# A change to a kernel

A Trainium2 kernel in Tile. Each change is traced through the code before it is run; then its result is given, and at the end why.

## The inputs

From the reference program:

~~~python
D_MODEL = 1024
BATCH = 1
SEQ = 256
DEPTH = 2
GRID_W = 64
CTX_LEN = 256
SSM_GROUP_CH = 16
SSM_GROUPS = 16
SSM_WIDTH = SSM_GROUPS * SSM_GROUP_CH
SSM_STATE = 64
DT_MIN = 0.001
DT_MAX = 0.1
FNET_GROUPS = 4
FNET_GROUP_CH = 64
FNET_WIDTH = FNET_GROUPS * FNET_GROUP_CH
NA_HEADS = 8
NA_HEAD_DIM = 64
NA_WIDTH = NA_HEADS * NA_HEAD_DIM
WIN_ROWS = 8
WIN_COLS = 16
ROPE_THETA = 10000.0
N_BRANCH = 3
D_FF = 2816
N_MOD = 9
LN_EPS = 1e-6
DN_ALPHA = (2 * DEPTH) ** 0.25
DN_BETA = (8 * DEPTH) ** -0.25
COL_SSM = 0
COL_K = COL_SSM + SSM_WIDTH
COL_V = COL_K + NA_WIDTH
COL_CTX_END = COL_V + NA_WIDTH
COL_FNET = COL_CTX_END
COL_Q = COL_FNET + FNET_WIDTH
COL_GATE = COL_Q + NA_WIDTH
W_IN = COL_GATE + N_BRANCH * D_MODEL
kernel_name = 'hybrid_s5_fnet_natten_macaron_deepnorm'
~~~

The reference program's inputs, by name, type and shape:

~~~text
x: float32 [1, 256, 1024]
c: float32 [1, 1024]
ctx: float32 [1, 256, 1024]
c_ctx: float32 [1024]
w_mod: float32 [2, 1024, 9216]
b_mod: float32 [2, 9216]
ln_g: float32 [2, 3, 1024]
ln_b: float32 [2, 3, 1024]
ffn_w_gate: float32 [2, 2, 1024, 2816]
ffn_w_up: float32 [2, 2, 1024, 2816]
ffn_w_down: float32 [2, 2, 2816, 1024]
w_in: float32 [2, 1024, 5120]
ssm_log_dt: float32 [2, 2, 16]
ssm_a_re: float32 [2, 2, 16, 64]
ssm_a_im: float32 [2, 2, 16, 64]
ssm_b_re: float32 [2, 2, 16, 64, 16]
ssm_b_im: float32 [2, 2, 16, 64, 16]
ssm_c_re: float32 [2, 2, 16, 16, 64]
ssm_c_im: float32 [2, 2, 16, 16, 64]
ssm_d: float32 [2, 256]
ssm_w_glu: float32 [2, 256, 256]
ssm_b_glu: float32 [2, 256]
na_rpb: float32 [2, 8, 15, 31]
w_br_ssm: float32 [2, 256, 1024]
w_br_fnet: float32 [2, 256, 1024]
w_br_na: float32 [2, 512, 1024]
w_out: float32 [2, 1024, 1024]
~~~

## The kernel

This version passes the check below. Parts that the changes do not touch are left out, as marked.

~~~python
from contextlib import ExitStack
import numpy as np
import concourse.bass as bass
import concourse.tile as tile
from concourse import mybir
from concourse.masks import make_identity
F32 = mybir.dt.float32
F32R = mybir.dt.float32r
I32 = mybir.dt.int32
AF = mybir.ActivationFunctionType
OP = mybir.AluOpType
D = 1024
DFF = 2816
NFF = DFF // 128
DEPTH = 2
KT = 8
# ... lines 17 to 20 left out
Z_PR, Z_PI, Z_T, Z_F, Z_RHO, ZN = 0, 36, 72, 200, 208, 212
class Kernel:
    def __init__(self, tc, ctx, I, out):
        self.tc, self.nc, self.I, self.out = tc, tc.nc, I, out
        E = ctx.enter_context
        P = lambda **k: E(tc.tile_pool(**k))
        self.const = P(name="const", bufs=1)
        self.wraw = P(name="wraw", bufs=3)
        self.whl = P(name="whl", bufs=4)
        self.sm = P(name="sm", bufs=6)
        self.dram = P(name="dram", bufs=1, space=bass.MemoryType.DRAM)
    def pool(self, es, name):
        return es.enter_context(self.tc.tile_pool(name=name, bufs=1, reuse_waits="tile"))
    def psum(self, es, **n):
        for k, b in n.items():
            setattr(self, "ps" + k, es.enter_context(self.tc.tile_pool(
                name="ps" + k, bufs=b, space=bass.MemoryType.PSUM, reuse_waits="tile")))
    def chunk(self, ap, n=2048):
        nc = self.nc
        res = []
        for o in range(0, n, 1024):
            m = min(1024, n - o)
            raw = self.wraw.tile([128, 1024], F32, name="raw", tag="raw")
            nc.sync.dma_start(raw[:, :m], ap[:, o:o + m])
# ... lines 45 to 51 stand in the diff
        mm = self.nc.tensor.matmul
        mm(ps, a[0], b[0], start=start, stop=False)
        mm(ps, a[0], b[1], start=False, stop=False)
        mm(ps, a[1], b[0], start=False, stop=stop)
    def setup(self):
        nc, I, C = self.nc, self.I, self.const
        self.h = C.tile([128, 4, D], F32, name="h")
        nc.scalar.dma_start(self.h[:, 0:2], I["hx"][:, 0:2])
# ... lines 60 to 65 stand in the diff
        nc.sync.dma_start(cr, I["cT"])
        self.cT = C.tile([128, KT, 32], F32, name="cTs")
        nc.scalar.activation(self.cT, cr, AF.Silu)
        self.bmT = C.tile([128, DEPTH, 72], F32, name="bmT")
        nc.sync.dma_start(self.bmT, I["b_modT"])
        self.modT = C.tile([128, 48, 2], F32, name="modT", bufs=2)
        self.modT = {0: self.modT}
        self.uhi = C.tile([128, KT, 512], F32R, name="uhi")
# ... lines 74 to 79 stand in the diff
            self.modT[l] = self.const.tile([128, 48, 2], F32, name="modT", tag="modT", bufs=2)
        ps = self.psd.tile([128, 512], F32, name="pm", tag="d")
        for r in range(2):
            for hf in range(2):
                w = self.wmp.tile([128, 2, 512], F32, name="wm", tag="wm", bufs=2)
                nc.sync.dma_start(w, I["w_mod"][l, n, r, :, 2 * hf:2 * hf + 2])
                for j in range(2):
                    q = 2 * hf + j
# ... lines 88 to 90 left out
        nc.scalar.copy(sb, ps)
        i, half = divmod(n, 2)
        if i % 3 != 2:
            pt = self.psd.tile([128, 4, 128], F32, name="pmt", tag="d")
            for j in range(4):
                nc.tensor.transpose(pt[:, j], sb[:, 128 * j:128 * j + 128], self.ident)
            red = self.sm.tile([128, 4, 2], F32, name="mred", tag="mred", bufs=2)
            nc.vector.tensor_reduce(red, pt.rearrange("p j (q r) -> p j r q", q=4)[:, :, 0:2, :],
                                    axis=mybir.AxisListType.X, op=OP.add)
            slot = 8 * (i - i // 3) + 4 * half
            b = self.bmT[:, l, 4 * n:4 * n + 4, None].to_broadcast([128, 4, 2])
            nc.vector.scalar_tensor_tensor(self.modT[l][:, slot:slot + 4], red, 1.0 if i % 3 == 1 else 0.0, b,
                                           op0=OP.add, op1=OP.add)
        else:
            p2 = self.psd.tile([128, 512], F32, name="pm2", tag="d")
            nc.tensor.matmul(p2[:2], self.sel, sb, start=True, stop=True)
            br = self.sm.tile([2, 512], F32, name="br", tag="br", bufs=1)
# ... lines 108 to 112 left out
            if (l, i) not in self.gdram:
                self.gdram[l, i] = self.dram.tile([2, D], F32, name=f"gd{l}{i}")
            nc.sync.dma_start(self.gdram[l, i][:, 512 * half:512 * half + 512], row)
    def bn(self, tt, ch):
        if ch == 0 or tt not in self.bst:
            self.bst[tt] = self.sm.tile([128, 2, 6], F32, name="bst", tag="bst")
        self.nc.vector.bn_stats(self.bst[tt][:, ch], self.h[:, tt, 512 * ch:512 * ch + 512])
    def rsqrt(self, var, scale):
# ... lines 121 to 123 left out
        nc.vector.tensor_scalar(v[:, 0:1], var, scale, LN_EPS, op0=OP.mult, op1=OP.add)
        nc.vector.tensor_scalar(yi, v[:, 0:1].bitcast(I32), 1, None, op0=OP.arith_shift_right)
        nc.vector.tensor_scalar(yi, yi, -1.0, float(0x5F3759DF), op0=OP.mult, op1=OP.add)
        nc.vector.tensor_scalar(v[:, 1:2], v[:, 0:1], -0.5, None, op0=OP.mult)
        for _ in range(3):
            nc.vector.scalar_tensor_tensor(v[:, 3:4], y, v[:, 1:2], y, op0=OP.mult, op1=OP.mult)
            nc.vector.scalar_tensor_tensor(y, v[:, 3:4], 1.5, y, op0=OP.add, op1=OP.mult)
        return y
    def row_stats(self, tt):
        mv = self.sm.tile([128, 2], F32, name="mv", tag="mv")
        self.nc.vector.bn_aggr(mv, self.bst.pop(tt))
        return mv[:, 0:1], self.rsqrt(mv[:, 1:2], 1.0)
    def modulate(self, pool, l, slot, tt, nmu, rs):
# ... lines 137 to 140 left out
        nc.scalar.activation(xn, self.h[:, tt], AF.Identity, bias=nb, scale=rs)
        s = TT_S[tt]
        cs = slice(128 * tt, 128 * tt + 128)
        for g in range(2):
            pt = self.psd.tile([128, 4, 128], F32, name="put", tag="d")
            for j in range(4):
                nc.tensor.transpose(pt[:, j], xn[:, 128 * (4 * g + j):128 * (4 * g + j) + 128], self.ident)
            v = pool.tile([128, 4, 128], F32, name="uv", tag="uv", bufs=2)
            for j in range(4):
                k = 4 * g + j
                sh = self.modT[l][:, 8 * slot + k, s:s + 1]
# ... lines 152 to 159 stand in the diff
        for s in streams:
            t = pool.tile([128, D], F32, name=f"gbc{s}", tag=f"gbc{s}", bufs=1)
            nc.sync.dma_start(t, self.gdram[l, gate][s:s + 1, :].to_broadcast([128, D]))
# ... lines 163 to 168 left out
    def evac(self, pool, nrm, tt, ch, ps, first, final):
        nc = self.nc
        cs = slice(512 * ch, 512 * ch + 512)
        t = pool.tile([128, 512], F32, name="ev", tag="ev", bufs=2)
        nc.vector.tensor_mul(t, ps, nrm[TT_S[tt]][:, cs])
        hh = self.h[:, tt, cs]
        if first:
            nc.vector.scalar_tensor_tensor(hh, hh, ALPHA, t, op0=OP.mult, op1=OP.add)
        else:
            nc.vector.tensor_add(hh, hh, t)
        if final:
            self.bn(tt, ch)
    def boundary(self, pool, nrm, tt, nxt):
        nc, sm = self.nc, self.sm
        h = self.h[:, tt]
        mu, rs = self.row_stats(tt)
# ... lines 185 to 187 left out
        nc.vector.scalar_tensor_tensor(h, xn, rs, nrm["b"], op0=OP.mult, op1=OP.add, accum_out=q[:, 0:1])
        if nxt is None:
            nc.sync.dma_start(self.out[128 * tt:128 * tt + 128], h)
# ... lines 191 to 193 left out
        self.modulate(pool, nxt[0], nxt[1], tt, q[:, 1:2], self.rsqrt(q[:, 2:3], 1.0 / D))
    def ffn(self, l, f, tiles, nxt, mid, fill):
        tc, nc, I = self.tc, self.nc, self.I
        T = 128 * len(tiles)
# ... lines 198 to 200 left out
        with ExitStack() as es:
            pool = self.wmp = self.pool(es, f"ffn{l}{f}")
            self.psum(es, g=4, d=4)
            nrm = None
            for fh in range(2):
                gt = []
                m = 0
                while m < 11:
# ... lines 209 to 211 left out
                    if mid and (fh or m > 3):
                        self.mod_chunk(*mid.pop(0))
                if nrm is None:
                    nrm = self.load_norm(pool, l, ni, gate, sorted({TT_S[t] for t in tiles}))
                for ch in range(2):
# ... lines 217 to 219 left out
                    ws = {}
                    def step(k, t):
                        i = tiles.index(t)
                        hi, lo = ws[k]
                        self.mm3(ps[t], (gt[k][:, 0, 128 * i:128 * i + 128], gt[k][:, 1, 128 * i:128 * i + 128]),
                                 (hi, lo), start=k == 0, stop=k == 10)
                    for k0, n in groups:
                        w = self.chunk(I["w_dn"][l, f, fh, ch, :, k0:k0 + n].rearrange("p k c -> p (k c)"), 512 * n)
                        for j in range(n):
                            hi, lo = w[j // 2]
                            o = 512 * (j % 2)
                            ws[k0 + j] = (hi[:, o:o + 512], lo[:, o:o + 512])
                        if not last or k0 == 0:
                            for k in range(k0, k0 + n):
                                for t in tiles:
                                    step(k, t)
                    if last:
                        for part in (tiles[:2], tiles[2:]):
                            for t in part:
                                for k in range(3, 11):
                                    step(k, t)
# ... lines 241 to 247 left out
    def gate_up(self, pool, l, f, ff, n, T):
        nc = self.nc
        gt, W, PS = [], [], []
        for i in range(n):
            W.append(self.chunk(self.I["w_gu"][l, f, ff + i]))
# ... lines 253 to 258 stand in the diff
                    for j in range(4):
                        k = 4 * kh + j
                        u = (self.uhi[:, k, a:b], self.ulo[:, k, a:b])
                        for i in range(2):
# ... lines 263 to 268 stand in the diff
            g32 = pool.tile([128, 512], F32, name="g32", tag="g32", bufs=2)
            nc.vector.tensor_mul(g32[:, :T], sg[:, :T], pu[:, :T])
            gg = pool.tile([128, 2, 512], F32R, name="gT", tag="gT", bufs=11)
            nc.scalar.copy(gg[:, 0, :T], g32[:, :T])
            nc.vector.tensor_sub(gg[:, 1, :T], g32[:, :T], gg[:, 0, :T].bitcast(F32))
            gt.append(gg)
        return gt
    def exp_acc(self, W, out, x):
        V = self.nc.vector
        MAGIC = 12582912.0
        t, k, r, p = W("xt"), W("xk"), W("xr"), W("xp")
        V.tensor_scalar(t, x, -170.0, 170.0, op0=OP.max, op1=OP.min)
        V.tensor_scalar(k, t, 1.4426950408889634, MAGIC, op0=OP.mult, op1=OP.add)
        V.tensor_scalar(k, k, MAGIC, None, op0=OP.subtract)
        V.scalar_tensor_tensor(r, k, -0.693359375, t, op0=OP.mult, op1=OP.add)
        V.scalar_tensor_tensor(r, k, 2.12194440e-4, r, op0=OP.mult, op1=OP.add)
        c = [1.0, 1 / 2, 1 / 6, 1 / 24, 1 / 120, 1 / 720, 1 / 5040]
        V.tensor_scalar(p, r, c[6], None, op0=OP.mult)
        for i in range(5, -1, -1):
            V.scalar_tensor_tensor(p, p, c[i], r, op0=OP.add, op1=OP.mult)
        V.tensor_scalar(p, p, 1.0, None, op0=OP.add)
        V.tensor_scalar(t, k, 0.5, MAGIC, op0=OP.mult, op1=OP.add)
        V.tensor_scalar(t, t, MAGIC, None, op0=OP.subtract)
        V.tensor_sub(k, k, t)
        for e in (t, k):
            b = W("xb", I32)
            V.tensor_scalar(b, e, 127.0, 8388608.0, op0=OP.add, op1=OP.mult)
            V.tensor_mul(p, p, b.bitcast(F32))
        V.tensor_copy(out, p)
    def sincos(self, W, sn, cs, x):
        V = self.nc.vector
        MAGIC = 12582912.0
        k, r, q = W("tk"), W("tr"), W("tq")
        V.tensor_scalar(k, x, 0.15915494309189535, MAGIC, op0=OP.mult, op1=OP.add)
        V.tensor_scalar(k, k, MAGIC, None, op0=OP.subtract)
# ... lines 304 to 307 left out
        V.scalar_tensor_tensor(r, k, -c1, x, op0=OP.mult, op1=OP.add)
        V.scalar_tensor_tensor(r, k, -c2, r, op0=OP.mult, op1=OP.add)
        V.scalar_tensor_tensor(r, k, -c3, r, op0=OP.mult, op1=OP.add)
        V.tensor_scalar(r, r, 0.5, None, op0=OP.mult)
        V.tensor_mul(q, r, r)
        fact = [1.0]
        for i in range(1, 15):
            fact.append(fact[-1] * i)
        a, b = W("ta"), W("tb")
        V.tensor_scalar(a, q, 1 / fact[13], None, op0=OP.mult)
        V.tensor_scalar(b, q, 1 / fact[14] * -1, None, op0=OP.mult)
        for i in range(5, 0, -1):
            sg = -1.0 if i % 2 else 1.0
            V.scalar_tensor_tensor(a, a, sg / fact[2 * i + 1], q, op0=OP.add, op1=OP.mult)
        for i in range(6, 0, -1):
            sg = -1.0 if i % 2 else 1.0
            V.scalar_tensor_tensor(b, b, sg / fact[2 * i], q, op0=OP.add, op1=OP.mult)
        V.scalar_tensor_tensor(a, a, 1.0, r, op0=OP.add, op1=OP.mult)
        V.tensor_scalar(b, b, 1.0, None, op0=OP.add)
        V.scalar_tensor_tensor(sn, a, 2.0, b, op0=OP.mult, op1=OP.mult)
        V.tensor_mul(a, a, a)
        V.tensor_scalar(cs, a, -2.0, 1.0, op0=OP.mult, op1=OP.add)
    def zoh(self):
        nc, I = self.nc, self.I
        V = nc.vector
        self.zd = self.dram.tile([DEPTH, 8, 128, ZN], F32, name="zd")
        with ExitStack() as es:
            pool = self.pool(es, "zoh")
            n = 32 * DEPTH
            def W(name, dt=F32, shape=(n,)):
                return pool.tile([128, *shape], dt, name=name, tag=name, bufs=1)
# ... lines 339 to 350 left out
            pr, pi = W("pr", shape=(9, n)), W("pi", shape=(9, n))
# ... lines 352 to 368 left out
            rho = W("rho")
            V.tensor_mul(rho, mag, mag)
            V.tensor_mul(rho, rho, rho)
            V.tensor_mul(rho, rho, rho)
            f = W("f", shape=(2, n))
            den = W("den")
# ... lines 375 to 377 left out
            V.tensor_scalar(u, pr[:, 1], -1.0, None, op0=OP.add)
# ... lines 379 to 389 left out
            for nm in ("t1", "t2"):
                T[nm] = W(nm + "c", shape=(8, n)), W(nm + "s", shape=(8, n))
                V.memset(T[nm][0][:, 0], 1.0)
                V.memset(T[nm][1][:, 0], 0.0)
            def square():
# ... lines 395 to 401 left out
                V.tensor_scalar(t, t, -0.5, 1.5, op0=OP.mult, op1=OP.add)
# ... lines 403 to 410 left out
            pk = W("pk", shape=(DEPTH, 8, ZN))
            for src, off, signed in ((pr, Z_PR, 0), (pi, Z_PI, 1)):
# ... lines 413 to 415 left out
                for l in range(DEPTH):
                    for e in range(4):
                        s_ = sv[:, :, l, :, e].rearrange("p j w -> p w j")
                        V.tensor_copy(pk[:, l, :, off + 9 * e:off + 9 * e + 9], s_ if e < 2 else s_[:, :, ::-1])
            V.tensor_scalar(f[:, 1], f[:, 1], sgn, None, op0=OP.mult)
            for l in range(DEPTH):
                ls = slice(32 * l, 32 * l + 32)
                by_unit = lambda z: z[:, ls].rearrange("p (w e) -> p w e", w=8)
                for i, (nm, j) in enumerate((("t1", 0), ("t1", 1), ("t2", 0), ("t2", 1))):
                    src = T[nm][j]
                    if j and not l:
                        V.tensor_scalar(src, src, sgn, None, op0=OP.mult)
                    for a_ in range(8):
                        V.tensor_copy(pk[:, l, :, Z_T + 32 * i + a_:Z_T + 32 * i + 32:8], by_unit(src[:, a_]))
                V.tensor_copy(pk[:, l, :, Z_F:Z_F + 4], by_unit(f[:, 0]))
                V.tensor_copy(pk[:, l, :, Z_F + 4:Z_F + 8], by_unit(f[:, 1]))
                V.tensor_copy(pk[:, l, :, Z_RHO:Z_RHO + 4], by_unit(rho))
                nc.sync.dma_start(self.zd[l].rearrange("u p z -> p u z"), pk[:, l])
    def ssm_start(self, l, pool):
        nc, I = self.nc, self.I
        self.nsg = pool.tile([128, 1], F32, name="nsg")
        nc.sync.dma_start(self.nsg, I["nsgn"])
        self.msk = pool.tile([128, 64], F32, name="msk")
        nc.gpsimd.memset(self.msk, 1.0)
        nc.gpsimd.memset(self.msk[:, 0:1], 0.0)
        self.dd = pool.tile([16, 16, 16], F32, name="dd")
# ... lines 442 to 451 stand in the diff
        nc.sync.dma_start(Z, self.zd[l, u])
# ... lines 453 to 459 stand in the diff
        G.tensor_add(bb[:, 0], bb[:, 0], bt)
        G.tensor_mul(bb[:, 1], prm[:, 1], fr)
        G.tensor_mul(bt, prm[:, 0], fi)
        G.tensor_sub(bb[:, 1], bb[:, 1], bt)
        G.tensor_scalar(prm[:, 2:4], prm[:, 2:4], self.nsg, None, op0=OP.mult)
        pw = [Z[:, o:o + 36].rearrange("p (c j) -> p c j", j=9)[:, :, :, None]
              .to_broadcast([128, 4, 9, 16]) for o in (Z_PR, Z_PI)]
        wbs, ca, tm = T("wbs", [128, 4, 9, 16]), T("ca", [128, 4, 9, 16], 2), T("tm", [128, 4, 9, 16])
        for dst, a, b in ((wbs, bb[:, 0], bb[:, 1]), (ca, prm[:, 2], prm[:, 3])):
            x = lambda z: z[:, :, None, :].to_broadcast([128, 4, 9, 16])
            G.tensor_mul(dst, pw[0], x(a))
# ... lines 471 to 478 stand in the diff
        G.tensor_mul(tab[:, 0], t1[0], t2[0])
        G.tensor_mul(tx, t1[1], t2[1])
        G.tensor_sub(tab[:, 0], tab[:, 0], tx)
        G.tensor_mul(tab[:, 1], t1[0], t2[1])
        G.tensor_mul(tx, t1[1], t2[0])
        G.tensor_add(tab[:, 1], tab[:, 1], tx)
# ... lines 485 to 518 stand in the diff
        V.tensor_mul(x2[lo], ts[hi], pv[hi])
# ... lines 520 to 535 stand in the diff
            mm(py[:NR, g], U[:, g, :NR], mt[:, g], start=True, stop=False)
            mm(py[:NR, g], H[:, g, :NR], ca[:, g, 1:9], start=False, stop=False)
            mm(py[:NR, g], H[:, 2 + g, :NR], ca[:, 2 + g, 0:8], start=False, stop=True)
# ... lines 539 to 544 stand in the diff
        a = pool.tile([64, 1024], F32, name="ga", tag="ga", bufs=1)[:NR]
        nc.scalar.activation(a, x, AF.Square)
        nc.vector.tensor_scalar(a, a, 0.044715, 1.0, op0=OP.mult, op1=OP.add)
# ... lines 548 to 553 stand in the diff
        nc.scalar.activation(yg.rearrange("p (n t) -> p t n", t=8), pt[:, :, :NR], AF.Copy, scale=0.5)
    def glu(self, l, pool, yS, T):
        nc, I = self.nc, self.I
        w = pool.tile([128, 2, 256], F32, name="wglu", tag="p", bufs=3)
        nc.sync.dma_start(w, I["w_glu"][l])
        b = pool.tile([128, 2], F32, name="bglu")
        nc.sync.dma_start(b, I["b_glu"][l])
        nc.vector.tensor_scalar(b, b, 0.5, None, op0=OP.mult)
        pz = [self.pss.tile([128, 512], F32, name="psz", tag="s") for m in range(2)]
        for m in range(2):
            for k in range(2):
                nc.tensor.matmul(pz[m][:, :T], w[:, k, 128 * m:128 * m + 128], yS[:, k, :T],
                                 start=k == 0, stop=k == 1)
        for m in range(2):
            th = pool.tile([128, 512], F32, name="gth", tag="p", bufs=3)
            nc.scalar.activation(th[:, :T], pz[m][:, :T], AF.Tanh, bias=b[:, m:m + 1], scale=0.5)
            nc.vector.scalar_tensor_tensor(yS[:, m, :T], th[:, :T], 1.0, yS[:, m, :T], op0=OP.add, op1=OP.mult)
    def fnet(self, l, pool, zf, yF, T):
        nc, I = self.nc, self.I
        cs = pool.tile([128, 256], F32, name="dft64")
        nc.sync.dma_start(cs, I["dft64"])
        big = pool.tile([128, 2, 2, 256], F32, name="dft256", tag="PT", bufs=2)
        nc.sync.dma_start(big, I["dft256"])
        for s in range(T // 256):
            A = pool.tile([128, 2, 2, 2, 128], F32, name="fA", tag="PT", bufs=2)
            for t in range(2):
                pa = self.psa.tile([128, 2, 256], F32, name="psf", tag="a")
                for c in range(2):
# ... lines 582 to 593 stand in the diff
        nc.tensor.matmul(pp[:, :256], self.perm, src, start=True, stop=True)
        t = pool.tile([128, 256], F32, name="rt", tag="rt", bufs=1)
        nc.gpsimd.tensor_mul(t, src, self.rcos)
        nc.vector.tensor_mul(dst, pp[:, :256], self.rsin)
        nc.vector.tensor_add(dst, dst, t)
    def softmax_x(self, l, pool, h, qt, kr, qr):
        nc, I = self.nc, self.I
        V, sm = nc.vector, self.sm
        b = 64 * (h % 2)
        ps = self.psa.tile([128, 512], F32, name="pss_", tag="a")
        nc.tensor.matmul(ps, qr[b:b + 64, 128 * qt:128 * qt + 128], kr[b:b + 64], start=True, stop=True)
# ... lines 605 to 619 left out
    def softmax_c(self, pool, h, kr, qr):
        nc, V = self.nc, self.nc.vector
        b = 64 * (h % 2)
        ps = self.psa.tile([128, 2, 256], F32, name="psc_", tag="a")
        for qt in range(2):
            o = 256 + 128 * qt
            nc.tensor.matmul(ps[:, qt], qr[b:b + 64, o:o + 128], kr[b:b + 64, 256:], start=True, stop=True)
# ... lines 627 to 638 left out
    def transpose_p(self, pool, p, dst):
        nc = self.nc
        pt = self.psa.tile([128, 4, 128], F32, name="ppt", tag="a")
# ... lines 642 to 649 stand in the diff
        PT, PC, P = {}, {}, {}
        def first(j):
            hh, i = jobs[j]
            h = 2 * pair + hh
            P[j] = self.softmax_x(l, pool, h, i, kr, qr) if i < 2 else self.softmax_c(pool, h, kr, qr)
        def second(j):
            hh, i = jobs[j]
            if i < 2:
                if i == 0:
                    PT[hh] = pool.tile([128, 4, 256], F32, name="PT", tag="PT", bufs=2)
                self.transpose_p(pool, P[j], PT[hh][:, :, 128 * i:128 * i + 128])
            else:
                PC[hh] = pool.tile([128, 2, 256], F32, name="PC", tag="PC", bufs=1)
                self.transpose_p(pool, P[j], PC[hh].rearrange("p k (q c) -> p q k c", q=2))
        po = {}
        def pv(hh):
            b, c = 64 * hh, 128 * pair + 64 * hh
            if not po:
                po[0] = self.psa.tile([128, 512], F32, name="po", tag="a")
            parts = [(0, PT[hh], 4)] + ([(256, PC[hh], 2)] if T == 512 else [])
            for o, q, n in parts:
                for k in range(n):
                    nc.tensor.matmul(po[0][b:b + 64, o:o + 256], v[:, 4 - n + k, c:c + 64], q[:, k],
# ... lines 673 to 787 stand in the diff
                with ExitStack() as e2:
                    pool = self.wmp = self.pool(e2, f"m4{l}")
                    nrm = self.load_norm(pool, l, 1, 5, sorted({TT_S[t] for t in tiles}))
                    for ch in range(2):
                        w = [x for i in range(2) for x in self.chunk(I["w_out"][l, ch, i])]
                        ps = {t: self.psd.tile([128, 512], F32, name="pd", tag="d") for t in tiles}
                        def step_(k, t):
                            hi, lo = w[k // 2]
                            o = 512 * (k % 2)
                            ts = slice(128 * t, 128 * t + 128)
                            self.mm3(ps[t], (yT[:, 0, k, ts], yT[:, 1, k, ts]),
                                     (hi[:, o:o + 512], lo[:, o:o + 512]), start=k == 0, stop=k == 7)
                        if ch == 0:
                            for k in range(KT):
# ... lines 802 to 805 left out
                        else:
                            for t in tiles:
                                step_(0, t)
                            for t in tiles:
                                for k in range(1, KT):
# ... lines 811 to 815 left out
    def merge(self, l, pool, ys, yT, T, stationary):
        nc, I = self.nc, self.I
        yS, yF, yN = ys
        bh = pool.tile([128, 2, 8, 512], F32R, name="bh")
        for j in range(8):
            src = (yS[:, j] if j < 2 else yF[:, j - 2] if j < 4 else yN[:, j - 4])[:, :T]
            sc = 0.5 if j < 2 else 1.0
            nc.scalar.activation(bh[:, 0, j, :T], src, AF.Copy, scale=sc)
# ... lines 824 to 841 stand in the diff
                ps = self.psd.tile([128, 512], F32, name="pdb", tag="d")
                for j in range(j0, j1):
                    hi, lo = wb[j // 4]
                    o = 256 * (j % 4) + 128 * (d % 2)
                    self.mm3(ps[:, :T], (hi[:, o:o + 128], lo[:, o:o + 128]),
                             (bh[:, 0, j, :T], bh[:, 1, j, :T]), start=j == j0, stop=j == j1 - 1)
                nc.vector.scalar_tensor_tensor((t if b else y)[:, :T], th[:, b, :T], 1.0, ps[:, :T],
                                               op0=OP.add, op1=OP.mult)
                if b:
                    nc.vector.tensor_add(y[:, :T], y[:, :T], t[:, :T])
            nc.scalar.activation(yT[:, 0, d, :T], y[:, :T], AF.Copy, scale=0.5)
            nc.vector.scalar_tensor_tensor(yT[:, 1, d, :T], y[:, :T], 0.5, yT[:, 0, d, :T].bitcast(F32),
                                           op0=OP.mult, op1=OP.subtract)
    def run(self):
        self.setup()
        with ExitStack() as es:
            self.psum(es, d=4)
            pool = self.wmp = self.pool(es, "in")
# ... lines 860 to 884 left out
def host(inp):
# ... lines 886 to 890 left out
    cT = np.zeros((128, KT, 32), np.float32)
    cT[:, :, 0] = f("c")[0].reshape(KT, 128).T
    cT[:, :, 1] = f("c_ctx").reshape(KT, 128).T
# ... lines 894 to 907 left out
    w = f("w_in")
    cols = [np.arange(0, 256), np.arange(1280, 1536), np.arange(768, 1024), np.arange(1024, 1280)]
    for p in range(4):
        cols.append(np.concatenate([256 + 128 * p + np.arange(128), 1536 + 128 * p + np.arange(128)]))
    gates = [2048 + b * D + d * 128 + np.arange(128) for d in range(KT) for b in range(3)]
# ... lines 913 to 930 left out
    br, bi = (cols32(f("ssm_b_" + x)).transpose(0, 2, 1, 3) for x in ("re", "im"))
# ... lines 932 to 970 left out
    I = {n: nc.dram_tensor("in_" + n, a.shape, mybir.dt.from_np(a.dtype), kind="ExternalInput").ap()
         for n, a in arrays.items()}
# ... lines 973 to 977 left out
~~~

## The check

Each version is built for the chip and then run in the instruction-level simulator with its race detector on. The run must end, and the outputs must be finite and agree with the reference within bounds. A version can fail by a data race, a semaphore race, a deadlock, NaN or inf, wrong values, a read of memory that it has not written, or a refusal by the build. The simulator fills memory that was never written with NaN and refuses most reads of bytes that still belong to an earlier tile. Tile gives a tile its slot at its first write; tiles of one tag take their slots in the order in which the code first writes them, while other ready work may be reordered; a deadlock over slots is found when the kernel is built.

## Change 1, to the kernel above

~~~diff
--- before.py
+++ after.py
@@ -45,7 +45,9 @@
             hi = self.whl.tile([128, 1024], F32R, name="whi", tag="whi")
             lo = self.whl.tile([128, 1024], F32R, name="wlo", tag="wlo")
             nc.scalar.copy(hi[:, :m], raw[:, :m])
-            nc.vector.tensor_sub(lo[:, :m], raw[:, :m], hi[:, :m].bitcast(F32))
+            self.nlo += 1
+            e = nc.gpsimd if self.pool_lo and self.nlo % self.pool_lo == 0 else nc.vector
+            e.tensor_sub(lo[:, :m], raw[:, :m], hi[:, :m].bitcast(F32))
             res.append((hi, lo))
         return res
     def mm3(self, ps, a, b, start, stop):
@@ -60,6 +62,7 @@
         nc.scalar.dma_start(self.h[:, 2:4], I["hx"][:, 2:4])
         self.ident = C.tile([128, 128], F32, name="ident")
         make_identity(nc, self.ident)
+        self.gates = {}
         self.sel = C.tile([128, 2], F32, name="sel")
         nc.sync.dma_start(self.sel, I["sel"])
         cr = self.const.tile([128, KT, 32], F32, name="cr")
@@ -74,6 +77,8 @@
         self.ulo = C.tile([128, KT, 512], F32R, name="ulo")
         self.gdram = {}
         self.bst = {}
+        self.lag, self.gw = (3, 2, 1), {}
+        self.nlo, self.pool_lo = 0, 4
     def mod_chunk(self, l, n):
         nc, I = self.nc, self.I
         if l not in self.modT:
@@ -152,8 +157,8 @@
                 sc = self.modT[l][:, 8 * slot + 8 + k, s:s + 1]
                 nc.scalar.activation(v[:, j], pt[:, j], AF.Identity, bias=sh, scale=sc)
             ks = slice(4 * g, 4 * g + 4)
-            nc.vector.tensor_copy(self.uhi[:, ks, cs], v)
-            nc.vector.tensor_sub(self.ulo[:, ks, cs], v, self.uhi[:, ks, cs].bitcast(F32))
+            nc.scalar.copy(self.uhi[:, ks, cs], v)
+            nc.gpsimd.tensor_sub(self.ulo[:, ks, cs], v, self.uhi[:, ks, cs].bitcast(F32))
     def load_norm(self, pool, l, i, gate, streams):
         nc, I = self.nc, self.I
         r = {}
@@ -253,6 +258,9 @@
             PS.append([self.psg.tile([128, 512], F32, name="p" + x, tag="g") for x in "gu"])
         parts = [(0, T)] if n == 1 else [(0, T // 2), (T // 2, T)]
         for a, b in parts:
+            pr = ExitStack()
+            if n == 2 and a == 0:
+                pr.enter_context(self.tc.high_priority(offset=600))
             for c in range(n):
                 for kh in range(2):
                     hi, lo = W[c][kh]
@@ -263,6 +271,7 @@
                             o = 512 * i + 128 * j
                             self.mm3(PS[c][i][:, a:b], (hi[:, o:o + 128], lo[:, o:o + 128]), u,
                                      start=k == 0, stop=k == 7)
+            pr.close()
         for pg, pu in PS:
             sg = pool.tile([128, 512], F32, name="sg", tag="sg", bufs=2)
             nc.scalar.activation(sg[:, :T], pg[:, :T], AF.Silu)
@@ -442,10 +451,10 @@
         dr = pool.tile([16, 16, 16], F32, name="dr", tag="x1", bufs=1)
         nc.sync.dma_start(dr.rearrange("p g c -> p (g c)"), I["ssm_d"][l:l + 1].to_broadcast([16, 256]))
         nc.gpsimd.tensor_mul(self.dd, dr, self.ident[:16, None, :16].to_broadcast([16, 16, 16]))
-    def ssm_unit(self, l, pool, u, Zs, yh, NR):
+    def ssm_prep(self, l, pool, u):
         nc, I = self.nc, self.I
-        G, V = nc.gpsimd, nc.vector
-        T = lambda nm, shape, bufs=1, dt=F32: pool.tile(shape, dt, name=nm, tag=nm, bufs=bufs)
+        G = nc.gpsimd
+        T = lambda nm, shape, bufs=1: pool.tile(shape, F32, name=nm, tag=nm, bufs=bufs)
         prm = T("sprm", [128, 4, 4, 16], 2)
         nc.sync.dma_start(prm, I["ssm_bc"][l, u])
         Z = T("zk", [128, ZN], 2)
@@ -453,7 +462,7 @@
         col = lambda off: Z[:, off:off + 4]
         fr = col(Z_F)[:, :, None].to_broadcast([128, 4, 16])
         fi = col(Z_F + 4)[:, :, None].to_broadcast([128, 4, 16])
-        bb = T("bb", [128, 2, 4, 16])
+        bb = T("bb", [128, 2, 4, 16], 2)
         bt = T("bt", [128, 4, 16])
         G.tensor_mul(bb[:, 0], prm[:, 0], fr)
         G.tensor_mul(bt, prm[:, 1], fi)
@@ -471,8 +480,7 @@
             G.tensor_mul(tm, pw[1], x(b))
             G.tensor_add(dst, dst, tm)
         tab = T("tab", [128, 2, 4, 8, 8])
-        tt_ = [Z[:, Z_T + 32 * i:Z_T + 32 * i + 32].rearrange("p (c a) -> p c a", a=8)
-               for i in range(4)]
+        tt_ = [Z[:, Z_T + 32 * i:Z_T + 32 * i + 32].rearrange("p (c a) -> p c a", a=8) for i in range(4)]
         t1 = [z[:, :, :, None].to_broadcast([128, 4, 8, 8]) for z in tt_[:2]]
         t2 = [z[:, :, None, :].to_broadcast([128, 4, 8, 8]) for z in tt_[2:]]
         tx = tm.rearrange("p c j k -> p (c j k)")[:, :256].rearrange("p (c a b) -> p c a b", c=4, a=8)
@@ -485,34 +493,49 @@
         rho = T("rho", [128, 4, 64])
         G.tensor_mul(rho, col(Z_RHO)[:, :, None].to_broadcast([128, 4, 64]),
                      self.msk[:, None, :].to_broadcast([128, 4, 64]))
+        H = T("H", [128, 4, 64], 2)
+        G.memset(H[:, 0:2, 32:33], 0.0)
+        G.memset(H[:, 2:4, 63:64], 0.0)
+        return dict(bb=bb, wbs=wbs, ca=ca, tab=tab, rho=rho, H=H)
+    def ssm_s1(self, l, pool, u, q):
+        nc = self.nc
+        T = lambda nm, shape, bufs=1: pool.tile(shape, F32, name=nm, tag=nm, bufs=bufs)
         pt = self.pss.tile([128, 4, 128], F32, name="pst", tag="s")
         for c in range(4):
-            nc.tensor.transpose(pt[:, c], wbs[:, c, c // 2:c // 2 + 8].rearrange("p s c -> p (s c)"), self.ident)
-        wb = T("wb", [128, 4, 128])
+            nc.tensor.transpose(pt[:, c], q["wbs"][:, c, c // 2:c // 2 + 8].rearrange("p s c -> p (s c)"),
+                                self.ident)
+        wb = q["wb"] = T("wb", [128, 4, 128])
         nc.scalar.copy(wb, pt)
         pk = self.pss.tile([16, 4, 8, 16], F32, name="psk", tag="s")
         for c in range(4):
-            nc.tensor.matmul(pk[:, c], bb[:, 0, c], ca[:, c, c // 2:c // 2 + 8], start=True, stop=True)
+            nc.tensor.matmul(pk[:, c], q["bb"][:, 0, c], q["ca"][:, c, c // 2:c // 2 + 8], start=True, stop=True)
         kk = T("kk", [16, 2, 15, 16])
         nc.scalar.copy(kk[:, :, 0:8], pk[:, 2:4])
         nc.scalar.copy(kk[:, :, 8:15], pk[:, 0:2, 1:8])
-        V.tensor_add(kk[:, :, 7], kk[:, :, 7], pk[:, 0:2, 0])
-        G.tensor_add(kk[:, :, 7], kk[:, :, 7], self.dd[:, 2 * u:2 * u + 2])
-        mt = T("mt", [128, 2, 128], 2)
-        for s in range(8):
-            nc.sync.dma_start(mt[16 * s:16 * s + 16], kk[:, :, s:s + 8].rearrange("p g b c -> p g (b c)"))
+        nc.vector.tensor_add(kk[:, :, 7], kk[:, :, 7], pk[:, 0:2, 0])
+        nc.vector.tensor_add(kk[:, :, 7], kk[:, :, 7], self.dd[:, 2 * u:2 * u + 2])
+        kd = self.dram.tile([16, 2, 240], F32, name=f"kd{l}{u}")
+        nc.sync.dma_start(kd, kk.rearrange("p g b c -> p g (b c)"))
+        mt = q["mt"] = T("mt", [128, 2, 128], 2)
+        base = kd[:]
+        nc.sync.dma_start(mt, bass.AP(tensor=base.tensor, offset=base.offset,
+                                      ap=[[16, 8], [480, 16], [240, 2], [1, 128]]))
+    def ssm_s2(self, pool, u, q, Zs):
+        nc = self.nc
+        V = nc.vector
+        T = lambda nm, shape, bufs=1: pool.tile(shape, F32, name=nm, tag=nm, bufs=bufs)
         pu = self.pss.tile([128, 2, 64], F32, name="psu", tag="s")
         for g in range(2):
             nc.tensor.transpose(pu[:, g], Zs[:, 2 * (u % 4) + g].rearrange("n s c -> n (s c)"), self.ident[:64, :64])
-        U = T("U", [128, 2, 64], 2)
+        U = q["U"] = T("U", [128, 2, 64], 2)
         nc.scalar.copy(U, pu)
+        yield 1
         pv = self.pss.tile([128, 4, 64], F32, name="psv", tag="s")
         for c in range(4):
             g = c % 2
             rhs = U[:, g].rearrange("p (h n) -> p h n", h=2)[:, ::-1, :] if c < 2 else U[:, g, ::-1]
-            nc.tensor.matmul(pv[:, c], wb[:, c], rhs, start=True, stop=True)
-        tc_ = tab[:, 0].rearrange("p c a b -> p c (a b)")
-        ts = tab[:, 1].rearrange("p c a b -> p c (a b)")
+            nc.tensor.matmul(pv[:, c], q["wb"][:, c], rhs, start=True, stop=True)
+        tc_, ts = (q["tab"][:, i].rearrange("p c a b -> p c (a b)") for i in range(2))
         x1, x2, gs = T("x1", [128, 4, 64]), T("x2", [128, 4, 64]), T("gs", [128, 4, 64])
         lo, hi = slice(0, 64), slice(64, 128)
         V.tensor_mul(x1, tc_, pv)
@@ -520,16 +543,17 @@
         V.tensor_mul(x2[hi], ts[lo], pv[lo])
         V.tensor_add(x1, x1, x2)
         flat = lambda z: z.rearrange("p c n -> p (c n)")
-        V.tensor_tensor_scan(flat(gs), flat(rho), flat(x1), 0.0, op0=OP.mult, op1=OP.add)
+        V.tensor_tensor_scan(flat(gs), flat(q["rho"]), flat(x1), 0.0, op0=OP.mult, op1=OP.add)
         V.tensor_mul(x1, tc_, gs)
         V.tensor_mul(x2[lo], ts[hi], gs[hi])
         V.tensor_mul(x2[hi], ts[lo], gs[lo])
-        H = T("H", [128, 4, 64], 2)
-        G.memset(H[:, 0:2, 32:33], 0.0)
-        G.memset(H[:, 2:4, 63:64], 0.0)
+        H = q["H"]
         V.tensor_sub(H[:, 0:2, 33:64], x1[:, 0:2, 0:31], x2[:, 0:2, 0:31])
         V.tensor_sub(H[:, 0:2, 0:32], x1[:, 0:2, 31:63], x2[:, 0:2, 31:63])
         V.tensor_sub(H[:, 2:4, 62::-1], x1[:, 2:4, 0:63], x2[:, 2:4, 0:63])
+    def ssm_s3(self, u, q, yh, NR):
+        nc = self.nc
+        U, H, ca, mt = q["U"], q["H"], q["ca"], q["mt"]
         py = self.pss.tile([64, 2, 128], F32, name="psy", tag="s")
         for g in range(2):
             mm = nc.tensor.matmul
@@ -539,6 +563,37 @@
         for g in range(2):
             ch = 32 * (u % 4) + 16 * g
             nc.scalar.copy(yh[:NR, :, ch:ch + 16], py[:NR, g].rearrange("n (t c) -> n t c", t=8))
+    def ssm_stream(self, l, pool, zt, yS, T):
+        NR = T // 8
+        nc = self.nc
+        zv = zt.rearrange("(n s) c -> n s c", s=8)
+        q, Zs, yh = {}, {}, {}
+        def load(hf):
+            zr = pool.tile([64, 8, 128], F32, name="zr", tag="ga", bufs=1)
+            nc.sync.dma_start(zr, zv[:, :, 128 * hf:128 * hf + 128])
+            Zs[hf] = pool.tile([64, 8, 8, 16], F32, name="Zs", tag="Zs", bufs=1)
+            nc.scalar.copy(Zs[hf], zr.rearrange("n s (g c) -> n g s c", g=8)[:, :, ::-1])
+            yh[hf] = pool.tile([64, 8, 128], F32, name="yh", tag="yh", bufs=1)
+        q[0] = self.ssm_prep(l, pool, 0)
+        yield self.lag[0]
+        load(0)
+        self.ssm_s1(l, pool, 0, q[0])
+        for u in range(8):
+            yield 1
+            yield from self.ssm_s2(pool, u, q[u], Zs[u // 4])
+            if u < 7:
+                q[u + 1] = self.ssm_prep(l, pool, u + 1)
+            yield self.lag[1]
+            self.ssm_s3(u, q[u], yh[u // 4], NR)
+            if u < 7:
+                yield self.lag[2]
+                self.ssm_s1(l, pool, u + 1, q[u + 1])
+            if u % 4 == 3:
+                yield from self.ssm_half(l, pool, yh[u // 4], yS[:, u // 4, :T], NR)
+                if u == 3:
+                    load(1)
+        yield 1
+        self.glu(l, pool, yS, T)
     def ssm_half(self, l, pool, yh, yg, NR):
         nc = self.nc
         x = yh[:NR].rearrange("n t c -> n (t c)")
@@ -548,6 +603,7 @@
         nc.vector.tensor_mul(a, a, x)
         nc.scalar.activation(a, a, AF.Tanh, scale=0.7978845608028654)
         nc.vector.scalar_tensor_tensor(x, a, 1.0, x, op0=OP.add, op1=OP.mult)
+        yield 1
         pt = self.pss.tile([128, 8, 64], F32, name="psyt", tag="s")
         for t in range(8):
             nc.tensor.transpose(pt[:, t, :NR], yh[:NR, t], self.ident[:NR, :NR])
@@ -582,12 +638,14 @@
                     o = 256 * s + 128 * t
                     nc.tensor.matmul(pa[:, c], zf[c][:, o:o + 128], cs, start=True, stop=True)
                 nc.scalar.copy(A[:, t].rearrange("p c i k -> p (c i k)"), pa.rearrange("p c k -> p (c k)"))
+            yield 1
             po = self.psa.tile([128, 2, 256], F32, name="pso", tag="a")
             for c in range(2):
                 for i in range(4):
                     t, j = divmod(i, 2)
                     nc.tensor.matmul(po[:, c], A[:, t, c, j], big[:, t, j], start=i == 0, stop=i == 3)
             nc.scalar.activation(yF[:, :, 256 * s:256 * s + 256], po, AF.Copy, scale=1.0 / 128)
+            yield 1
     def rope(self, pool, src, dst):
         nc = self.nc
         pp = self.psa.tile([128, 512], F32, name="psr", tag="a")
@@ -642,8 +700,21 @@
         for i in range(4):
             nc.tensor.transpose(pt[:, i], p[:, 128 * i:128 * i + 128], self.ident)
         nc.scalar.copy(dst, pt)
-    def attention(self, l, pool, kr, qr, v, yN, pair, T):
-        nc = self.nc
+    def attention(self, l, pool, pk, pq, v, yN, pair, T):
+        nc = self.nc
+        kx = pool.tile([128, 256], F32, name="kx", tag="kx", bufs=2)
+        kr = pool.tile([128, 512], F32, name="kr", tag="kr", bufs=2)
+        qr = pool.tile([128, 512], F32, name="qr", tag="qr", bufs=2)
+        nc.scalar.copy(kx, pk[:, :256])
+        nc.scalar.copy(kr[:, 256:], pk[:, 256:])
+        qx = pool.tile([128, 256], F32, name="qx", tag="kx", bufs=2)
+        nc.scalar.activation(qx, pq[:, :256], AF.Copy, scale=0.125)
+        if T == 512:
+            nc.scalar.activation(qr[:, 256:], pq[:, 256:], AF.Copy, scale=0.125)
+        yield 1
+        self.rope(pool, kx, kr[:, :256])
+        self.rope(pool, qx, qr[:, :256])
+        yield 1
         jobs = []
         for hh in range(2):
             jobs += [(hh, 0), (hh, 1)] + ([(hh, 2)] if T == 512 else [])
@@ -673,115 +744,123 @@
                                      start=k == 0, stop=k == n - 1, tile_position=(0, b))
         first(0)
         for j in range(len(jobs)):
+            yield 1
             if j + 1 < len(jobs):
                 first(j + 1)
             second(j)
             if j == len(jobs) // 2 - 1:
+                yield 1
                 pv(0)
+        yield 1
         pv(1)
-        po = po[0]
-        nc.scalar.copy(yN[:, pair, :T], po[:, :T])
+        nc.scalar.copy(yN[:, pair, :T], po[0][:, :T])
+    @staticmethod
+    def interleave(main, sides):
+        live = True
+        while live or sides:
+            if live:
+                live = next(main, 0) is None
+            for x in list(sides):
+                x[0] -= 1
+                if x[0] <= 0 or not live:
+                    x[0] = next(x[1], 0)
+                    if not x[0]:
+                        sides.remove(x)
+    def gate_cols(self, l, d, T, stationary):
+        self.gates[d] = []
+        for b in range(3):
+            i, c = divmod(3 * d + b, 2)
+            if i not in self.gw:
+                self.gw = {i: self.chunk(self.I["w_in"][l, 8 + i])}
+            ps = self.psg.tile([128, 512], F32, name="pgg", tag="g")
+            self.gates[d].append(ps)
+            yield from stationary(self.gw[i], c, T, ps)
     def mixer(self, l, tiles, nxt, fill):
         nc, I = self.nc, self.I
         T = 128 * len(tiles)
         NR = T // 8
         W = lambda i: self.chunk(I["w_in"][l, i])
-        def moving(i, store):
-            w = W(i)
-            for tp in range(2):
-                ps = self.psg.tile([128, 2, 256], F32, name="pgm", tag="g")
-                for t in range(2):
-                    tt = 2 * tp + t
-                    cs = slice(128 * tt, 128 * tt + 128)
-                    for k in range(KT):
-                        hi, lo = w[k // 4]
-                        o = 256 * (k % 4)
-                        self.mm3(ps[:, t], (self.uhi[:, k, cs], self.ulo[:, k, cs]),
-                                 (hi[:, o:o + 256], lo[:, o:o + 256]), start=k == 0, stop=k == 7)
-                store(tp, ps)
+        def moving(ws, stores, tps):
+            for tp in tps:
+                for w, store in zip(ws, stores):
+                    ps = self.psg.tile([128, 2, 256], F32, name="pgm", tag="g")
+                    for t in range(2):
+                        tt = 2 * tp + t
+                        cs = slice(128 * tt, 128 * tt + 128)
+                        for k in range(KT):
+                            hi, lo = w[k // 4]
+                            o = 256 * (k % 4)
+                            self.mm3(ps[:, t], (self.uhi[:, k, cs], self.ulo[:, k, cs]),
+                                     (hi[:, o:o + 256], lo[:, o:o + 256]), start=k == 0, stop=k == 7)
+                        if t == 0:
+                            yield
+                    store(tp, ps)
+                    yield
         def stationary(w, c, n, ps):
             for k in range(KT):
                 hi, lo = w[k // 4]
                 o = 256 * (k % 4) + 128 * c
                 self.mm3(ps[:, :n], (hi[:, o:o + 128], lo[:, o:o + 128]),
                          (self.uhi[:, k, :n], self.ulo[:, k, :n]), start=k == 0, stop=k == 7)
+                if k == 3 and n == 512:
+                    yield
+            yield
         with ExitStack() as eo:
             mo = self.pool(eo, f"mo{l}")
+            self.psum(eo, g=3)
             yS = mo.tile([128, 2, 512], F32, name="yS")
             yF = mo.tile([128, 2, 512], F32, name="yF")
             yN = mo.tile([128, 4, 512], F32, name="yN")
+            self.gates = {}
             with ExitStack() as es:
                 pool = self.pool(es, f"m1{l}")
-                self.psum(es, g=3, a=3, s=2)
+                self.psum(es, a=3, s=2)
                 self.perm = pool.tile([128, 128], F32, name="perm")
                 nc.sync.dma_start(self.perm, I["perm"])
                 self.rcos = pool.tile([128, 256], F32, name="rcos")
                 nc.sync.dma_start(self.rcos, I["rcos"])
                 self.rsin = pool.tile([128, 256], F32, name="rsin")
                 nc.sync.dma_start(self.rsin, I["rsin"])
-                self.ssm_start(l, pool)
                 zt = self.dram.tile([512, 256], F32, name=f"zt{l}")
+                v = pool.tile([128, 4, 512], F32, name="v")
+                sides = []
                 def store_z(tp, ps):
                     z = pool.tile([128, 2, 256], F32, name="zs", tag="zs", bufs=1)
                     nc.scalar.copy(z, ps)
                     nc.sync.dma_start(zt[256 * tp:256 * tp + 256].rearrange("(t p) c -> p t c", p=128), z)
-                moving(0, store_z)
-                zv = zt.rearrange("(n s) c -> n s c", s=8)
-                def half(hf, part):
-                    if part == 0:
-                        zr = pool.tile([64, 8, 128], F32, name="zr", tag="ga", bufs=1)
-                        for s in range(8):
-                            nc.sync.dma_start(zr[:, s], zv[:, 7 - s, 128 * hf:128 * hf + 128])
-                        self.Zs = pool.tile([64, 8, 8, 16], F32, name="Zs", tag="Zs", bufs=1)
-                        nc.scalar.copy(self.Zs, zr.rearrange("n s (g c) -> n g s c", g=8))
-                        self.yh = pool.tile([64, 8, 128], F32, name="yh", tag="yh", bufs=1)
-                    self.ssm_unit(l, pool, 4 * hf + part, self.Zs, self.yh, NR)
-                    if part == 3:
-                        self.ssm_half(l, pool, self.yh, yS[:, hf, :T], NR)
-                units = [(hf, p) for hf in range(2) for p in range(4)]
-                def step():
-                    if units:
-                        half(*units.pop(0))
-                step()
-                w = W(1)
-                zf = []
-                for c in range(2):
-                    ps = self.psg.tile([128, 512], F32, name="pgf", tag="g")
-                    stationary(w, c, T, ps)
-                    zf.append(pool.tile([128, 512], F32, name="zf", tag="kr", bufs=2))
-                    nc.scalar.copy(zf[c][:, :T], ps[:, :T])
-                self.fnet(l, pool, zf, yF, T)
-                step()
-                v = pool.tile([128, 4, 512], F32, name="v")
-                for i in range(2):
-                    moving(2 + i, lambda tp, ps: nc.vector.tensor_copy(
-                        v[:, 2 * tp:2 * tp + 2, 256 * i:256 * i + 256], ps))
-                    step()
-                for pair in range(4):
-                    w = W(4 + pair)
-                    pk = self.psg.tile([128, 512], F32, name="pgk", tag="g")
-                    stationary(w, 0, 512, pk)
-                    pq = self.psg.tile([128, 512], F32, name="pgq", tag="g")
-                    stationary(w, 1, T, pq)
-                    kx = pool.tile([128, 256], F32, name="kx", tag="kx", bufs=2)
-                    kr = pool.tile([128, 512], F32, name="kr", tag="kr", bufs=2)
-                    qr = pool.tile([128, 512], F32, name="qr", tag="qr", bufs=2)
-                    nc.scalar.copy(kx, pk[:, :256])
-                    nc.scalar.copy(kr[:, 256:], pk[:, 256:])
-                    qx = pool.tile([128, 256], F32, name="qx", tag="kx", bufs=2)
-                    nc.scalar.activation(qx, pq[:, :256], AF.Copy, scale=0.125)
-                    if T == 512:
-                        nc.scalar.activation(qr[:, 256:], pq[:, 256:], AF.Copy, scale=0.125)
-                    self.rope(pool, kx, kr[:, :256])
-                    self.rope(pool, qx, qr[:, :256])
-                    step()
-                    self.attention(l, pool, kr, qr, v, yN, pair, T)
-                while units:
-                    step()
-                self.glu(l, pool, yS, T)
+                def store_v(i):
+                    return lambda tp, ps: nc.vector.tensor_copy(
+                        v[:, 2 * tp:2 * tp + 2, 256 * i:256 * i + 256], ps)
+                def main():
+                    ws = [W(0), W(2)]
+                    self.ssm_start(l, pool)
+                    sides.append([0, self.ssm_stream(l, pool, zt, yS, T)])
+                    with self.tc.high_priority(offset=600):
+                        for _ in moving(ws, (store_z, store_v(0)), (0,)):
+                            pass
+                    yield
+                    yield from moving(ws, (store_z, store_v(0)), (1,))
+                    yield from moving([W(3)], [store_v(1)], (0, 1))
+                    for pair in range(4):
+                        w = W(4 + pair)
+                        pk = self.psg.tile([128, 512], F32, name="pgk", tag="g")
+                        yield from stationary(w, 0, 512, pk)
+                        pq = self.psg.tile([128, 512], F32, name="pgq", tag="g")
+                        yield from stationary(w, 1, T, pq)
+                        sides.append([1, self.attention(l, pool, pk, pq, v, yN, pair, T)])
+                    w = W(1)
+                    zf = []
+                    for c in range(2):
+                        ps = self.psg.tile([128, 512], F32, name="pgf", tag="g")
+                        yield from stationary(w, c, T, ps)
+                        zf.append(pool.tile([128, 512], F32, name="zf", tag="kr", bufs=2))
+                        nc.scalar.copy(zf[c][:, :T], ps[:, :T])
+                    sides.append([1, self.fnet(l, pool, zf, yF, T)])
+                    yield from self.gate_cols(l, 0, T, stationary)
+                self.interleave(main(), sides)
             with ExitStack() as es:
                 outer = self.pool(es, f"m2{l}")
-                self.psum(es, g=4, d=4)
+                self.psum(es, d=5)
                 yT = outer.tile([128, 2, KT, 512], F32R, name="yT")
                 with ExitStack() as e2:
                     self.merge(l, self.pool(e2, f"m3{l}"), (yS, yF, yN), yT, T, stationary)
@@ -824,18 +903,15 @@
             nc.vector.scalar_tensor_tensor(bh[:, 1, j, :T], src, sc, bh[:, 0, j, :T].bitcast(F32),
                                            op0=OP.mult, op1=OP.subtract)
         spans = ((0, 2), (2, 4), (4, 8))
-        gw = {}
         for d in range(KT):
             if d % 2 == 0:
                 wb = self.chunk(I["w_br"][l, d // 2])
             th = pool.tile([128, 3, 512], F32, name="th", tag="th", bufs=1)
-            for b in range(3):
-                i, c = divmod(3 * d + b, 2)
-                if i not in gw:
-                    gw = {i: self.chunk(I["w_in"][l, 8 + i])}
-                ps = self.psg.tile([128, 512], F32, name="pgg", tag="g")
-                stationary(gw[i], c, T, ps)
+            for b, ps in enumerate(self.gates.pop(d)):
                 nc.scalar.activation(th[:, b, :T], ps[:, :T], AF.Tanh, scale=0.5)
+            if d + 1 < KT:
+                for _ in self.gate_cols(l, d + 1, T, stationary):
+                    pass
             y = pool.tile([128, 512], F32, name="ym", tag="ym", bufs=1)
             t = pool.tile([128, 512], F32, name="yt", tag="yt", bufs=1)
             for b, (j0, j1) in enumerate(spans):
~~~

### Trace

1. The diff in order.
 - `chunk`: every fourth `lo` subtraction moves to GpSimd (`raw`, `whi`, `wlo`, all SBUF).
 - `setup`: new fields `gates`, `lag`, `gw`, `nlo`, `pool_lo`.
 - `modulate`: `uhi` is written by ScalarE and `ulo` by GpSimd.
 - `gate_up`: when `n == 2`, the first half of the matmuls runs under `high_priority`.
 - SSM: `ssm_unit` splits into `ssm_prep`, `ssm_s1`, `ssm_s2` and `ssm_s3`. `bb` gets 2 buffers, `H` is cleared early, and `mt` goes through a DRAM tile `kd`.
 - `ssm_stream`: new generator; `Zs` is reversed in the copy and no longer in the DMAs.
 - `ssm_half`, `fnet`, `attention`: become generators. `kx`, `kr`, `qr` are now made inside `attention`.
 - `interleave`, `gate_cols`, `mixer`: main and side generators are interleaved. PSUM is `g=3` outer, with `a=3, s=2` or `d=5` inner.
 - `merge`: takes the gate PSUM tiles from `self.gates`.

2. `chunk`, `modulate`. Are the operands legal on GpSimd? `raw`, `hi`, `lo`, `v`, `uhi` and `ulo` all lie in SBUF, so the Trainium skill's rule that GpSimd has no PSUM port is not touched. `self.nlo` is set in `setup`, which `run` calls first. Closed.

3. `gate_up`: `pr` is an `ExitStack`, closed in each trip. It alters priority only, not data.

4. `kd` and `mt`. Previously `mt[16*s+r, g, :]` took `kk[r, g, s:s+8]`, at offset 480r + 240g + 16s. The new pattern `[[16, 8], [480, 16], [240, 2], [1, 128]]` gives 16s + 480r + 240g + j, the same. The largest offset is 112 + 7200 + 240 + 127 = 7679 of 7680, so it is in bounds. The skill allows a source that repeats elements. The pattern names the tensor of `kd`, the one the preceding DMA wrote. Values agree.

5. `Zs`. Before, `zr[:, s]` held `zv[:, 7 - s]`. Now `zr` holds `zv` straight, and the view "n g s c" with `[:, :, ::-1]` reverses s. Same values.

6. `H`. Columns 32 of c 0..1 and 63 of c 2..3 are cleared in `ssm_prep`; `ssm_s2` writes 33:64 and 0:32, then 62..0. Every column is written before `ssm_s3` reads it. `H`, `ca` and `bb` have two buffers, and prep of u+1 comes after s1 of u. The other single-buffer tags (`wbs`, `tab`, `rho`) are read by s1 or s2 of u before prep of u+1. Closed.

7. PSUM totals: 3 + 3 + 2 = 8 banks in m1, and 3 + 5 = 8 in m2. Each fits the 8 banks the skill gives.

8. `interleave`. While `main` is live, each round takes one step of `main`, then one step of each side whose counter reaches 0. A side appended with counter 1 steps in that same round. With T = 512, `stationary` yields twice per call, so a pair takes 4 rounds. With R the round that appends attention 0, A0, A1, A2 and A3 start at R, R+4, R+8 and R+12.

9. Steps of one attention for T = 512, six jobs: s1 copies into `kx`, `kr`, `qr`; s2 ropes; s3 first(0); s4 first(1), second(0); s5 first(2), second(1); s6 first(3), second(2); s7 pv(0); s8 first(4), second(3); s9 first(5), second(4); s10 second(5); s11 pv(1). The last read of `kr` is first(5), in s9.

10. Does `kr` (`bufs=2`) collide among pairs? A2's s1 falls in R+8, where A0 runs s9 ahead of it in `sides`. A0's last read is already in the code, and A3 behind A1 behaves likewise. That closes for the pairs, but `zf` uses `tag="kr"` too.

11. `main` after pair 3. At R+12 it appends A3 and runs the first half of `psf` c=0; R+13 does the second half. At R+14 it writes `zf[0]` and starts c=1. At R+16 it writes `zf[1]`, appends `fnet` and begins `gate_cols`. The tag order is A0, A1, A2, A3, zf0, zf1. Two slots mean zf0 needs A2's `kr` released and zf1 needs A3's, since `fnet` keeps zf0 live. At R+16 A3 is only at s5: first(3), first(4) and first(5), all readers of its `kr`, come later in the code.

12. Can A3 simply be scheduled ahead while zf1 waits? That needs slots of `tag="a"`, `bufs=3`. At R+16, after A3's s5, `fnet` step 1 creates two `psf` tiles (t = 0, 1). Each is first written by the c=0 matmul on zf[0], then needs `zf[c]` with c=1 before `nc.scalar.copy(A[:, t]...)` can release it. Both therefore hold a slot until zf1 exists.

13. Next: at R+17 A3's s6 uses the third slot for first(3) and second(2), then `fnet` step 2 asks for `pso`, whose matmuls read `A`. At R+18 A3's s7 asks for `po`. First writes of one tag go in code order, so `po` and first(4)'s `pss_` stand behind `pso`. `pso` waits for `A`, `A` for the c=1 matmuls, those for zf[1], zf[1] for A3's `kr`, and that release for first(4) and first(5). This is a closed cycle.

14. Would it open if `po` overtook `pso`? `po` is allocated in pv(0) and kept until pv(1), so the two `psf` tiles and `po` would fill all three slots. first(4) would still have none. The cycle stands either way.

15. The same with T = 256: a pair takes 3 rounds, A2 starts at R+6 and A3 at R+9. `fnet` steps first at R+11, after A2's s6. A2's last `kr` read, first(3), is in s7 at R+12. The first write of `psf` needs zf[0], hence A2's `kr`, hence first(3), whose PSUM tile of tag "a" is behind `psf`. It is again a cycle, so the token count in the omitted `run` lines does not matter.

16. Does the earlier code show why this is new? It ran `fnet` to its end before any pair allocated `kr`, so zf never waited on an attention.

17. `gate_cols` and `merge`: three gate tiles for three "g" slots; `merge` reads them by Tanh before asking for the next three. No further fault there.

18. Weighing: the data of SSM, `mt` and `Zs` agree with the old code. The cycle through tags "kr" and "a" exists in the dependencies themselves, not in timing, and the build meets it while assigning slots, before anything runs. The forecast is a deadlock.

Verdict before the run: it deadlocks (chance of passing: 6 in 100).

### Result

The version deadlocked.

~~~text
DeadlockException: Deadlock detected!
Tile br_8444 (needed by I-8445, InstDMACopy from kernel.py::113) is waiting for a slot of tag 'br' (without tag= or offset=, a tile's tag is its name) of pool 'sm' (bufs=1); all of that tag's slots are held by br_8347.
Tile zf_5443 (needed by I-5444, InstTensorCopy from kernel.py::857) is waiting for a slot of tag 'kr' of pool 'm10' (bufs=2); all of that tag's slots are held by kr_5217, zf_5331.
Tile ppt_5558 (needed by I-5559, InstMatmult from kernel.py::701) is waiting for a slot of tag 'a' of pool 'psa' (bufs=3); all of that tag's slots are held by po_5353, psf_5532, psf_5536.
Tile pgg_5743 (needed by I-5744, InstMatmult from kernel.py::55) is waiting for a slot of tag 'g' of pool 'psg' (bufs=3); all of that tag's slots are held by pgf_5333, pgg_5457, pgg_5597.
Tile whi_6057 (needed by I-6059, InstTensorCopy from kernel.py::47) is waiting for a slot of tag 'whi' (without tag= or offset=, a tile's tag is its name) of pool 'whl' (bufs=4); all of that tag's slots are held by whi_5733, whi_5739, whi_6016, whi_6022.
Tile raw_6163 (needed by I-6164, InstDMACopy from kernel.py::44) is waiting for a slot of tag 'raw' (without tag= or offset=, a tile's tag is its name) of pool 'wraw' (bufs=3); all of that tag's slots are held by raw_6055, raw_6061, raw_6157.
If the tiles on a line above must be live at the same time, raise bufs= for their tag or give some of them another tag.
  line 1050, in kernel: with tile.TileContext(nc) as tc, ExitStack() as ctx:
~~~

## Trying a fix

Step 11 found it: `zf_5443` (tag `kr`) waits on A3's `kr_5217` beside `zf_5331`. In tag `a`, `psf_5532` and `psf_5536` await that zf; with `po_5353` they block `ppt_5558`. The repair must finish the `zf` readers before pair 0 asks for `kr`.

~~~diff
--- before.py
+++ after.py
@@ -842,11 +842,4 @@
                     yield from moving(ws, (store_z, store_v(0)), (1,))
                     yield from moving([W(3)], [store_v(1)], (0, 1))
-                    for pair in range(4):
-                        w = W(4 + pair)
-                        pk = self.psg.tile([128, 512], F32, name="pgk", tag="g")
-                        yield from stationary(w, 0, 512, pk)
-                        pq = self.psg.tile([128, 512], F32, name="pgq", tag="g")
-                        yield from stationary(w, 1, T, pq)
-                        sides.append([1, self.attention(l, pool, pk, pq, v, yN, pair, T)])
                     w = W(1)
                     zf = []
@@ -857,4 +850,11 @@
                         nc.scalar.copy(zf[c][:, :T], ps[:, :T])
                     sides.append([1, self.fnet(l, pool, zf, yF, T)])
+                    for pair in range(4):
+                        w = W(4 + pair)
+                        pk = self.psg.tile([128, 512], F32, name="pgk", tag="g")
+                        yield from stationary(w, 0, 512, pk)
+                        pq = self.psg.tile([128, 512], F32, name="pgq", tag="g")
+                        yield from stationary(w, 1, T, pq)
+                        sides.append([1, self.attention(l, pool, pk, pq, v, yN, pair, T)])
                     yield from self.gate_cols(l, 0, T, stationary)
                 self.interleave(main(), sides)
~~~

At T = 512 `fnet` last reads `zf` two rounds after its append, and pair 0 asks for `kr` after four; at T = 256 the figures are zero and three. The move also ends the sharing of tag `PT` with pair 3, which a separate tag for `zf` would have left deadlocked. No space is added. `pgg` still finds a third slot beside `pk` and `pq`. The remaining risk is a fault hidden so far in `kd` or left-out softmax lines. Chance of passing: 82 in 100.

The patched version passed the check.

The run confirms that the patched version passes the check; it was not run on a chip. The patch cures the fault. It gives up `fnet` as filler beside pair 3 and the gate columns. The cause's "must" is too strong: draining the attentions before `zf` is written would also do. The forecast's claim that a separate tag for `zf` would still deadlock through `PT` follows from the code at T = 512, but no run tested it.

## Why change 1 failed

The rule, tiles of one tag first written in code order, comes from the check above. In straight code such as this kernel's, tiles are safe when, in every tag, the accesses that free a slot, writes as well as reads, stand earlier in the code than every tile that waits for it. Before the change `fnet` ran to its end before any pair allocated `kr`, so `zf` never stood behind an attention still in progress.

On a chip. The build stops while the instructions are being ordered, so no program exists and nothing reaches a chip.

The trace in hindsight. The forecast before the first run was right. Steps 11 and 12 decided it: zf1 behind pair 3's `kr`, and two `psf` held while they need zf1.

Step 13 is false in "A3's s6 uses the third slot". Pair 2 starts at R+8, so its s7, `pv(0)`, falls at R+14 and its `pv(1)` at R+18; its `po` already holds that slot. The first waiter in "a" is a `ppt`, not `pso`. At R+17 pair 2's s10, `second(5)`, stands ahead of pair 3 and `fnet`. Step 14 has the right three tiles but takes `po` for pair 3's. Step 11 misnames the tile that `main` fills at R+12: the code calls it `pgf`, and `psf` is the tile of `fnet`.

The trace also leaves out tag `PT`, `bufs=2`, which `fnet` shares with the attentions through `dft256` and `fA`. At T = 512 both are asked for at R+16, after pair 2's second and pair 3's first `PT`, so `fA` waits for pair 3's `pv(0)`, while the two `psf` wait for `fA`. Running `fnet` ahead of the pairs ends both waits; the tag `PT` itself is still shared.

Step 15's T = 256 case was not run as such: the numbers of the first message fit T = 512.

To carry over. When work is split into interleaved generators, list the first writes of each shared tag in the new code order, and check whether a tile that waits for a slot is needed by consumers that hold another tag's slots, or that stand there ahead of the readers which would free the first slot, counting accumulators of earlier jobs that are still open. Do so for every tag that the moved work shares.
